# A change to a kernel

A Trainium2 kernel in Tile for eight cores. Each change is traced through the code before it is run; then its result is given, and at the end why.

## The inputs

From the reference program:

~~~python
D_MODEL = 1024
BATCH = 1
SEQ = 512
DEPTH = 1
MEM_LEN = 256
H_MEM = 4
MEM_HD = 128
MEM_WIDTH = H_MEM * MEM_HD
Q_BLOCK = 128
H_MLA = 8
MLA_NOPE = 64
MLA_ROPE = 32
MLA_V = 64
Q_LORA = 384
KV_LORA = 256
ROPE_THETA = 10000.0
MLA_WIDTH = H_MLA * MLA_V
H_FOX = 8
FOX_HD = 64
FOX_WIDTH = H_FOX * FOX_HD
MIX_WIDTH = MLA_WIDTH + FOX_WIDTH
IN_SIZES = (Q_LORA, KV_LORA, MLA_ROPE, FOX_WIDTH, FOX_WIDTH, FOX_WIDTH, H_FOX)
IN_COLS = Q_LORA + KV_LORA + MLA_ROPE + 3 * FOX_WIDTH + H_FOX
D_FF = -(-(8 * D_MODEL) // (3 * 256)) * 256
EPS = 1e-6
kernel_name = "hymba_style_mla_fox_hybrid"
_drawn_inputs = setup_float32
def setup_float32(seed: int = 0) -> dict:
    key = jax.random.key(0)
    ks = jax.random.split(key, 24)
    def dense(k, shape, fan_in):
        return jax.random.normal(k, shape, jnp.float32) * (fan_in ** -0.5)
    def gain(k, shape):
        return 1.0 + 0.02 * jax.random.normal(k, shape, jnp.float32)
    return {
        "x": jax.random.normal(ks[0], (BATCH, SEQ, D_MODEL), jnp.float32),
        "mem": jax.random.normal(ks[1], (BATCH, MEM_LEN, D_MODEL), jnp.float32),
        "mix_norm_g": gain(ks[2], (DEPTH, D_MODEL)),
        "w_in": dense(ks[3], (DEPTH, D_MODEL, IN_COLS), D_MODEL),
        "cq_norm_g": gain(ks[4], (DEPTH, Q_LORA)),
        "ckv_norm_g": gain(ks[5], (DEPTH, KV_LORA)),
        "w_uq": dense(ks[6], (DEPTH, Q_LORA, H_MLA * (MLA_NOPE + MLA_ROPE)), Q_LORA),
        "w_ukv": dense(ks[7], (DEPTH, KV_LORA, H_MLA * (MLA_NOPE + MLA_V)), KV_LORA),
        "forget_bias": jax.random.uniform(ks[8], (DEPTH, H_FOX), jnp.float32, 2.0, 6.0),
        "mla_out_g": gain(ks[9], (DEPTH, MLA_WIDTH)),
        "fox_out_g": gain(ks[10], (DEPTH, FOX_WIDTH)),
        "w_out": dense(ks[11], (DEPTH, MIX_WIDTH, D_MODEL), MIX_WIDTH),
        "mem_q_norm_g": gain(ks[12], (DEPTH, D_MODEL)),
        "mem_kv_norm_g": gain(ks[13], (DEPTH, D_MODEL)),
        "w_mq": dense(ks[14], (DEPTH, D_MODEL, MEM_WIDTH), D_MODEL),
        "w_mkv": dense(ks[15], (DEPTH, D_MODEL, 2 * MEM_WIDTH), D_MODEL),
        "w_mo": dense(ks[16], (DEPTH, MEM_WIDTH, D_MODEL), MEM_WIDTH),
        "ffn_norm_g": gain(ks[17], (DEPTH, D_MODEL)),
        "w_gate": dense(ks[18], (DEPTH, D_MODEL, D_FF), D_MODEL),
        "w_up": dense(ks[19], (DEPTH, D_MODEL, D_FF), D_MODEL),
        "w_down": dense(ks[20], (DEPTH, D_FF, D_MODEL), D_FF),
        "final_norm_g": gain(ks[21], (D_MODEL,)),
    }
def setup_float32(seed=0):
    import zlib
    import numpy as np
    out = dict(_drawn_inputs(seed))
    spreads = {}
    factors = {'cq_norm_g': 5.555,
     'ckv_norm_g': 3.524,
     'mla_out_g': 5.284,
     'fox_out_g': 5.096,
     'mem_q_norm_g': 8.0,
     'mem_kv_norm_g': 8.0,
     'ffn_norm_g': 5.162,
     'final_norm_g': 2.74}
    for name, (base, spread) in spreads.items():
        noise = np.random.default_rng([zlib.crc32(name.encode()), seed]).standard_normal(out[name].shape)
        drawn = base * np.exp(spread * noise) if base else spread * noise
        out[name] = __import__('jax').numpy.asarray(drawn.astype(out[name].dtype))
    for name, factor in factors.items():
        out[name] = (out[name] * factor).astype(out[name].dtype)
    return out
def setup_inputs():
    return {k: jnp.asarray(v).astype(jnp.bfloat16) for k, v in setup_float32(0).items()}
~~~

## The kernel

This version passes the check below. Parts that the changes do not touch are left out, as marked.

~~~python
import numpy as np
from concourse import mybir
import concourse.bass as bass
from concourse.libnrt import PhysicalAddress, get_dma_mask_from_physical, logical_to_physical_core_id
AF = mybir.ActivationFunctionType
ALU = mybir.AluOpType
AX = mybir.AxisListType
BF = mybir.dt.bfloat16
HF = mybir.dt.float16
FR = mybir.dt.float32r
F32 = mybir.dt.float32
ALL = ("core_a", "core_b", "hbm")
GROUPS = [list(range(8))]
EPS = 1e-6
def input_shard_spec():
    return {
        "w_uq": (None, None, ALL),
        "w_ukv": (None, None, ALL),
        "w_mkv": (None, None, ALL),
        "w_gate": (None, None, ALL),
        "w_up": (None, None, ALL),
        "w_down": (None, ALL, None),
    }
def _tables():
# ... lines 25 to 36 left out
    J = np.zeros((32, 32), np.float32)
# ... lines 38 to 57 left out
def kernel(tc, ins, outs):
# ... lines 59 to 73 left out
    NOSYNC = mybir.DependencyInfo(mybir.DependencyClass.NoSync, mybir.DependencyReason.DATA)
    SYNC = mybir.DependencyInfo(mybir.DependencyClass.Sync, mybir.DependencyReason.DATA)
    with tc.sbuf_pool(name="s", bufs=1) as p, tc.psum_pool(name="ps", bufs=8) as pp:
        def T(shape, name, dt=HF, tag=None):
            return p.tile(shape, dt, name=name, tag=tag or name)
        def PS(shape, name, dt=F32):
            return pp.tile(shape, dt, name=name, tag="bank")
        with tc.manual_schedule(engines={mybir.EngineType.PE, mybir.EngineType.Activation, mybir.EngineType.DVE}):
            eps = T([128, 1], "eps", F32)
            nc.vector.memset(eps[:], EPS)
            zero = T([128, 512], "zero", BF)
            nc.vector.memset(zero[:], 0.0)
            pid = nc.partition_id()
            last = {}
            def raw(inst):
                return inst if isinstance(inst, mybir.Instruction) else inst.ins
            def dep(inst, earlier, kind=NOSYNC):
                tc.add_manual_dep(raw(inst), raw(earlier).name, kind, reason="order")
            def rsq(ss, scale, name, w=1):
                r = T([128, w], name, F32)
                nc.scalar.activation(r[:], ss, AF.Ln, scale=scale, bias=eps[:])
                last["rsq"] = nc.scalar.activation(r[:], r[:], AF.Exp, scale=-0.5)
                return r
            def warm(count, src, n=512):
                w = PS([128, 512], f"warm{len(last)}_{count}")
                last[f"w{len(last)}"] = 0
                for _ in range(count):
                    nc.tensor.matmul(w[:, 0:n], src[:, 0:128], src[:, 0:n], start=True, stop=True)
            cbf = T([128, 258], "cbf", BF)
            cbf2 = T([128, 836], "cbf2", BF)
# ... lines 104 to 115 left out
            gr2 = T([24, 128], "gr2", BF)
            w_in = ins["w_in"][0].rearrange("(k p) c -> p k c", p=128)
            wC0 = T([128, 8, 128], "wC0", BF)
            wA0 = T([128, 8, 128], "wA0", BF)
            wB0 = T([128, 8, 65], "wB0", BF)
            ktab = T([128, 1024], "ktab", F32)
            nc.gpsimd.memset(wC0[:, :, 80:96], 0.0)
            QF = T([128, 512], "QF")
            KF = T([128, 512], "KF")
            nc.gpsimd.memset(QF[64:66], 1.0)
            x4 = ins["x"][0].rearrange("(i p) c -> i p c", p=128)
            nc.sync.dma_start(out=xt[:, 0], in_=x4[0])
            nc.scalar.dma_start(out=cbf[:], in_=d_bf1[:, :])
            nc.scalar.dma_start(out=xt[:, 1], in_=x4[1])
            nc.sync.dma_start(out=xt[:, 2], in_=x4[2])
            nc.scalar.dma_start(out=xt[:, 3], in_=x4[3])
            nc.sync.dma_start(out=gr[0:8, :], in_=ins["mix_norm_g"][0].rearrange("(k c) -> k c", c=128))
            nc.scalar.preload_act_table_set("natural_log_exp_and_others")
            nc.sync.dma_start(out=wC0[:, :, 0:48], in_=w_in[:, :, bass.ds(pid * 48, 48)])
# ... lines 135 to 141 left out
            wuq0 = T([128, 3, 96], "wuq0", BF)
            wukv = T([128, 2, 128], "wukv", BF)
            for w_, d_, n_ in ((wuq0, "w_uq", 3), (wukv, "w_ukv", 2)):
                nc.sync.dma_start(out=w_[:], in_=ins[d_][0].rearrange("(p j) c -> p j c", j=n_))
            mems = T([128, 256], "mems", BF)
            for n in range(4):
                nc.sync.dma_start(out=mems[n * 32:(n + 1) * 32], in_=ins["mem"][0, bass.ds(pid * 32, 32), n * 256:(n + 1) * 256])
            nc.gpsimd.dma_start(out=ktab[96:128], in_=d_kt[:, :])
            gc = T([128, 1], "gc", BF)
            nc.gpsimd.dma_start(out=gc[0:48], in_=ins["cq_norm_g"][0, bass.ds(pid * 48, 48)].unsqueeze(1))
            nc.gpsimd.dma_start(out=gc[48:80], in_=ins["ckv_norm_g"][0, bass.ds(pid * 32, 32)].unsqueeze(1))
            fb = T([128, 1], "fb", BF)
            nc.gpsimd.dma_start(out=fb[:], in_=ins["forget_bias"][0:1, bass.ds(pid, 1)].partition_broadcast(128))
            fbf = T([128, 1], "fbf", F32)
            nc.gpsimd.tensor_copy(eyef[:], identb)
            nc.gpsimd.tensor_copy(ident[:], identb)
            wmkv = T([128, 8, 128], "wmkv", BF)
            w_mkv = ins["w_mkv"][0].rearrange("(k p) c -> p k c", p=128)
            nc.sync.dma_start(out=wmkv[:, 0:4], in_=w_mkv[:, 0:4])
            grow = 8
            gidx = {"mix_norm_g": 0}
            for nm, k in (("mem_q_norm_g", 8), ("mem_kv_norm_g", 8), ("ffn_norm_g", 8)):
                gidx[nm] = grow
                nc.sync.dma_start(out=gr2[grow - 8:grow - 8 + k, :], in_=ins[nm][0].rearrange("(k c) -> k c", c=128))
                grow += k
            go = T([128, 1], "go", BF)
            nc.sync.dma_start(out=go[0:64], in_=ins["mla_out_g"][0, bass.ds(pid * 64, 64)].unsqueeze(1))
            nc.sync.dma_start(out=go[64:128], in_=ins["fox_out_g"][0, bass.ds(pid * 64, 64)].unsqueeze(1))
            G = T([128, 32], "G", BF)
            g8 = T([128, 8, 128], "g8", BF)
            warm(7, zero)
            xT = T([128, 8, 512], "xT", BF, "mB")
            ss1 = T([128, 4], "ss1", F32)
# ... lines 175 to 178 left out
            for i in range(4):
# ... lines 180 to 186 left out
                if i == 1:
                    nc.vector.tensor_copy(G[:, 0:8], gps0[:])
                    last["g8"] = nc.gpsimd.tensor_copy(g8[:], G[:, 0:8].unsqueeze(2).to_broadcast([128, 8, 128]))
                nc.scalar.activation(junk[:], xt[:, i], AF.Square, accum_out=ss1[:, i:i + 1])
            warm(1, zero)
            for k in (0, 4):
                nc.vector.tensor_tensor(out=wC[:, k:k + 4], in0=wC0[:, k:k + 4], in1=g8[:, k:k + 4], op=ALU.mult)
# ... lines 194 to 196 left out
            nc.vector.tensor_tensor(out=wB[:], in0=wB0[:], in1=g8[:, :, 0:65], op=ALU.mult)
            dep(nc.gpsimd.dma_start(out=qtab[64:128], in_=d_qt[:, :]), last["g8"])
            dep(nc.gpsimd.memset(qtab[0:64], 1.0), last["g8"])
            r1 = rsq(ss1[:], 1.0 / 1024, "r1", 4)
            dgr = T([128, 4, 128], "dgr", FR)
            nc.vector.tensor_tensor(out=dgr[:], in0=eyef[:].unsqueeze(1).to_broadcast([128, 4, 128]),
                                    in1=r1[:].unsqueeze(2).to_broadcast([128, 4, 128]), op=ALU.mult)
            eL = T([128, 4, 2], "eL", F32)
            for c, w in enumerate((384.0, 256.0)):
                nc.gpsimd.tensor_scalar(out=eL[:, :, c], in0=ss1[:], scalar1=EPS * w / 1024, scalar2=EPS * EPS * w,
                                        op0=ALU.mult, op1=ALU.add)
            dge = T([128, 4, 128], "dge", FR)
            last["dge"] = nc.gpsimd.tensor_tensor(out=dge[:], in0=eyef[:].unsqueeze(1).to_broadcast([128, 4, 128]),
                                    in1=eL[:, :, 1:2].to_broadcast([128, 4, 128]), op=ALU.mult)
            nc.scalar.copy(cfr[:], cbf2[:, 512:836])
            nc.scalar.copy(fbf[:], fb[:])
            vps = PS([128, 4, 65], "vps")
            for i in range(4):
                for k in range(8):
                    nc.tensor.matmul(vps[:, i], xT[:, k, i * 128:(i + 1) * 128], wB[:, k], start=(k == 0), stop=(k == 7))
            nc.vector.tensor_tensor(out=wA[:, :, 0:64], in0=wA0[:, :, 0:64], in1=g8[:, :, 0:64], op=ALU.mult)
            cn = T([80, 512], "cn")
            nc.vector.tensor_scalar(out=cn[:], in0=cps[0:80], scalar1=gc[0:80], scalar2=None, op0=ALU.mult)
            ecl = T([128, 5, 512], "ecl")
            with tc.collective(replica_groups=GROUPS, shared_outs=[ecl[:]], sems=1, stream="c") as cc:
                inc = 0
                for ps_, js_ in ((slice(0, 48), slice(0, 3)), (slice(48, 80), slice(3, 5))):
                    inc += cc.remote_dma_broadcast_einops(ecl[:, js_], cn[ps_], remote_sem=cc.sems[0],
                                                          repeat="R (q j) f -> S (R q) j f", sizes={"q": 16})
                trig_c = cc.last_trigger
                dep(trig_c, last["dge"])
                cc.wait_inc(cc.sems[0], inc, acquire=[ecl[:]])
            nc.vector.tensor_tensor(out=wA[:, :, 64:128], in0=wA0[:, :, 64:128], in1=g8[:, :, 64:128], op=ALU.mult)
            csq = T([80, 512], "csq", FR)
            nc.scalar.activation(csq[:], cps[0:80], AF.Square)
            Rps = PS([128, 512], "Rps")
            nc.tensor.matmul(Rps[:], ones_r, dgr[:].rearrange("p i t -> p (i t)"), start=True, stop=True)
            pps = PS([2, 512], "pps")
            z = T([128, 4], "z", F32)
            za = T([128, 4], "za", F32)
            zm = T([128, 4], "zm", F32)
            nc.vector.tensor_tensor(out=z[:], in0=vps[:, :, 64], in1=r1[:], op=ALU.mult)
            nc.vector.tensor_scalar(out=zm[:], in0=z[:], scalar1=fb[:], scalar2=0.0, op0=ALU.add, op1=ALU.min)
            nc.scalar.activation(za[:], z[:], AF.Abs, bias=fbf[:])
            nc.scalar.activation(za[:], za[:], AF.Exp, scale=-1.0)
            nc.scalar.activation(za[:], za[:], AF.Ln, bias=1.0)
            nc.scalar.copy(cf[:], cbf2[:, 0:512])
            krc = T([128, 512], "krc", FR)
            krs = T([128, 512], "krs", FR)
            lf = T([128, 4], "lf", F32)
            nc.vector.tensor_tensor(out=lf[:], in0=zm[:], in1=za[:], op=ALU.subtract)
            nc.vector.tensor_tensor(out=krc[96:128], in0=cps[96:128], in1=ktab[96:128, 0:512], op=ALU.mult)
            nc.vector.tensor_tensor(out=krs[96:128], in0=cps[96:128], in1=ktab[96:128, 512:1024], op=ALU.mult)
            qkp = PS([128, 512], "qkp")
            cump = PS([128, 4], "cump")
            for k in range(4):
                nc.tensor.matmul(qkp[:], wA[:, k], xT[:, k], start=(k == 0), stop=False)
                if k == 0:
                    nc.tensor.matmul(pps[:], selc, csq[:], start=True, stop=True)
            nc.tensor.matmul(cump[:], ntri, lf[:], start=True, stop=False)
            for k in range(4, 8):
                nc.tensor.matmul(qkp[:], wA[:, k], xT[:, k], start=False, stop=(k == 7))
                if k < 7:
                    j = k - 4
                    nc.tensor.matmul(cump[:, j + 1:4], nones, lf[:, j:j + 1].to_broadcast([128, 3 - j]), start=False, stop=(j == 2))
            wuq = T([128, 3, 128], "wuq", BF)
            dep(nc.gpsimd.tensor_copy(wuq[:, :, 0:96], wuq0[:]), trig_c)
            dep(nc.gpsimd.tensor_scalar(out=wuq[:, :, 96:112], in0=wuq0[:, :, 80:96], scalar1=-1.0, scalar2=None, op0=ALU.mult), trig_c)
            last["wuq"] = nc.gpsimd.tensor_copy(wuq[:, :, 112:128], wuq0[:, :, 64:80])
            dep(last["wuq"], trig_c)
            psum_row = T([2, 512], "psum_row", FR)
            start_loads = nc.scalar.copy(psum_row[:], pps[:])
            est = T([16, 512], "est", FR)
            with tc.collective(replica_groups=GROUPS, shared_outs=[est[:]], sems=1, stream="cs") as cc:
                inc = cc.remote_dma_broadcast_einops(est[:], psum_row[:], remote_sem=cc.sems[0],
                                                     repeat="R p f -> S (R p) f")
                trig_s = cc.last_trigger
                dep(trig_s, last["wuq"])
                cc.wait_inc(cc.sems[0], inc, acquire=[est[:]])
            R = T([128, 512], "R", F32)
            nc.scalar.copy(R[:], Rps[:])
            ssm = T([128, 1], "ssm", F32)
            nc.scalar.activation(junk[:, 0:256], mems[:], AF.Square, accum_out=ssm[:])
            mtot = PS([128, 1], "mtot")
            nc.tensor.matmul(mtot[:], mod32, ssm[:], start=True, stop=True)
            rm = rsq(mtot[:], 1.0 / 1024, "rm")
            VF = T([128, 4, 64], "VF")
            nc.vector.tensor_tensor(out=VF[:], in0=vps[:, :, 0:64], in1=r1[:].unsqueeze(2).to_broadcast([128, 4, 64]),
                                    op=ALU.mult)
            HL = T([128, 4, 2], "HL")
            nc.vector.tensor_copy(HL[:, :, 0], cump[:])
            nc.vector.tensor_tensor(out=HL[:, :, 1], in0=cump[:], in1=HL[:, :, 0], op=ALU.subtract)
            htp = PS([2, 512], "htp", HF)
            for i in range(4):
                nc.tensor.transpose(htp[:, i * 128:(i + 1) * 128], HL[:, i], ident[:])
            nc.scalar.copy(KF[64:66], htp[:])
            nc.vector.tensor_tensor(out=KF[0:64], in0=qkp[64:128], in1=R[64:128], op=ALU.mult)
            nc.vector.scalar_tensor_tensor(out=QF[0:64], in0=qkp[0:64], scalar=0.125, in1=R[0:64], op0=ALU.mult, op1=ALU.mult)
            mn = T([128, 256], "mn")
            nc.vector.tensor_scalar(out=mn[:], in0=mems[:], scalar1=rm[:], scalar2=None, op0=ALU.mult)
            qp = PS([128, 512], "qp")
            for j in range(3):
                nc.tensor.matmul(qp[:], wuq[:, j], ecl[:, j], start=(j == 0), stop=(j == 2))
            RK = T([128, 512], "RK", F32)
            rk = nc.gpsimd.tensor_copy(RK[64:128], R[64:128])
            for e_ in (last["wuq"], last["dge"], trig_s):
                dep(rk, e_)
            hist, depth = [], [4]
            def load(out_, in_, after=None):
                inst = nc.sync.dma_start(out=out_, in_=in_)
                inst = raw(inst)
                if after is not None:
                    dep(inst, after, SYNC)
                if len(hist) >= depth[0]:
                    dep(inst, hist[-depth[0]], SYNC)
                hist.append(inst)
            load(wmkv[:, 4:8], w_mkv[:, 4:8], start_loads)
            xo = T([128, 512], "xo", BF)
            for n in range(2):
                load(xo[n * 64:(n + 1) * 64, :], ins["x"][0, bass.ds(pid * 64, 64), n * 512:(n + 1) * 512], start_loads)
            wo = T([128, 2, 4, 1024], "wo", BF)
            w_out = ins["w_out"][0].rearrange("(m p j) c -> m p j c", m=2, j=4)
            for m in (1, 0):
                for j in range(4):
                    load(wo[:, m, j], w_out[m, :, j], start_loads)
            wmq = T([128, 8, 512], "wmq", BF, "mC")
            for k in range(0, 8, 2):
                load(wmq[:, k:k + 2], ins["w_mq"][0].rearrange("(k p) c -> p k c", p=128)[:, k:k + 2])
            def late_loads(trig):
                depth[0] = 3
                wmo = T([128, 4, 1024], "wmo", BF, "mD")
                for k in range(4):
                    load(wmo[:, k:k + 1], ins["w_mo"][0].rearrange("(k p) c -> p k c", p=128)[:, k:k + 1], trig)
                wg = T([128, 8, 352], "wg", BF)
                wu = T([128, 8, 352], "wu", BF)
                for k in range(0, 8, 2):
                    load(wg[:, k:k + 2], ins["w_gate"][0].rearrange("(k p) c -> p k c", p=128)[:, k:k + 2], trig)
                    load(wu[:, k:k + 2], ins["w_up"][0].rearrange("(k p) c -> p k c", p=128)[:, k:k + 2], trig)
                wd = T([128, 3, 1024], "wd", BF)
                for k in range(2):
                    load(wd[:, k:k + 1], ins["w_down"][0, k * 128:(k + 1) * 128].rearrange("(k p) c -> p k c", p=128))
                load(wd[0:96, 2], ins["w_down"][0, 256:352])
                fgb = T([128, 256], "fgb", BF)
                for n in range(4):
                    load(fgb[n * 32:(n + 1) * 32],
                         ins["final_norm_g"][n * 256:(n + 1) * 256].unsqueeze(0).partition_broadcast(32))
                pick = T([128, 2, 2, 128], "pick", BF)
                load(pick[:], d_pick[:, :].rearrange("p (h e m) -> p h e m", h=2, e=2))
                return wmo, wg, wu, wd, fgb, pick
            class Head:
                pass
            def scores(tag, qT, kT, V, scale):
                H = Head()
                H.tag, H.V, H.scale = tag, V, scale
                H.l = T([128, 4], f"l{tag}", F32)
                H.nm = T([128, 4], f"nm{tag}", F32)
                H.PT = T([128, 4, 512], f"PT{tag}")
                H.O = T([128, 4, 64], f"O{tag}")
                H.sp, H.P = [], []
                H.qT, H.kT = qT, kT
                H.op = None
                return H
            def score(H, i):
                n = (i + 1) * 128
                sp = PS([128, 512], f"sp{H.tag}{i}")
                nc.tensor.matmul(sp[:, 0:n], H.qT(i), H.kT(n), start=True, stop=False)
                nc.tensor.matmul(sp[:, i * 128:n], identb, maskneg, start=False, stop=True)
                H.sp.append(sp)
            def soft(H, i):
                n, sp, tag = (i + 1) * 128, H.sp[i], H.tag
                nc.vector.tensor_reduce(out=H.nm[:, i:i + 1], in_=sp[:, 0:n], axis=AX.X, op=ALU.max, negate=True)
                P = T([128, 512], f"P{tag}{i}")
                if H.scale is None:
                    nc.scalar.activation(P[:, 0:n], sp[:, 0:n], AF.Exp, bias=H.nm[:, i:i + 1], accum_out=H.l[:, i:i + 1])
                else:
                    nb = T([128, 1], f"nb{tag}{i}", F32)
                    nc.vector.tensor_scalar(out=nb[:], in0=H.nm[:, i:i + 1], scalar1=H.scale[:, i:i + 1], scalar2=None,
                                            op0=ALU.mult)
                    nc.scalar.activation(P[:, 0:n], sp[:, 0:n], AF.Exp, bias=nb[:], scale=H.scale[:, i:i + 1],
                                         accum_out=H.l[:, i:i + 1])
                H.P.append(P)
            def flip(H, i):
                H.tp = getattr(H, "tp", {})
                tp = PS([128, 4, 128], f"tp{H.tag}{i}", HF)
                for j in range(i + 1):
                    nc.tensor.transpose(tp[:, j], H.P[i][:, j * 128:(j + 1) * 128], ident[:])
                H.tp[i] = tp
            def unflip(H, i, act=False):
                (nc.scalar.copy if act else nc.vector.tensor_copy)(H.PT[:, 0:i + 1, i * 128:(i + 1) * 128], H.tp[i][:, 0:i + 1])
            def pv(H, i):
                if H.op is None:
                    H.op = PS([128, 4, 64], f"op{H.tag}")
                for j in range(i + 1):
                    nc.tensor.matmul(H.op[:, i], H.PT[:, j, i * 128:(i + 1) * 128], H.V[:, j], start=(j == 0), stop=(j == i))
            def finish(H):
                rl = T([128, 4], f"rl{H.tag}", F32)
                nc.vector.reciprocal(rl[:], H.l[:])
                nc.vector.tensor_tensor(out=H.O[:], in0=H.op[:], in1=rl[:].unsqueeze(2).to_broadcast([128, 4, 64]), op=ALU.mult)
            oa = T([128, 2, 2, 4, 64], "oa")
            oT = T([128, 2, 512], "oT")
            otps = {}
            def to_tokens_pe(H, m):
                ps = slice(m * 64, (m + 1) * 64)
                otp = PS([128, 512], f"otp{m}", HF)
                for i in range(4):
                    nc.tensor.transpose(otp[ps, i * 128:(i + 1) * 128], H.O[:, i], ident[:])
                otps[m] = otp
            def to_tokens_send(m):
                ps = slice(m * 64, (m + 1) * 64)
                otp = otps[m]
                nc.vector.tensor_scalar(out=oT[ps, 0], in0=otp[ps], scalar1=go[ps], scalar2=None, op0=ALU.mult)
                nc.scalar.activation(oT[ps, 1], otp[ps], AF.Square)
                for v in range(2):
                    with tc.collective(replica_groups=GROUPS, shared_outs=[oa[:, m, v]], sems=1, stream=f"o{m}{v}") as cc:
                        inc = cc.remote_dma_broadcast_einops(oa[:, m, v], oT[ps, v].rearrange("p (s t) -> p s t", s=8),
                                                             remote_sem=cc.sems[0], rearrange="R (q j) S t -> S (R q) j t",
                                                             sizes={"q": 16})
                        trig = cc.last_trigger
                        cc.wait_inc(cc.sems[0], inc, acquire=[oa[:, m, v]])
                return trig
            def out_mm(m, j0, j1, y=None):
                y = y or PS([128, 512], f"y{m}")
                for j in range(j0, j1):
                    for n in range(2):
                        nc.tensor.matmul(y[n * 64:(n + 1) * 64], oa[:, m, 0, j], wo[:, m, j, n * 512:(n + 1) * 512],
                                         start=(j == 0), stop=(j == 3))
                return y
            HF_ = scores("f", lambda i: QF[0:66, i * 128:(i + 1) * 128], lambda n: KF[0:66, 0:n], VF, None)
            score(HF_, 0)
            score(HF_, 1)
            gps1 = PS([128, 24], "gps1", BF)
            nc.tensor.transpose(gps1[:], gr2[:], identb[0:24, 0:24])
            mtp_ = PS([128, 2, 4, 32], "mtp_", HF)
            for j in range(2):
                nc.tensor.transpose(mtp_[:, j], mn[:, j * 128:(j + 1) * 128], ident[:])
            soft(HF_, 0)
            soft(HF_, 1)
            mrow = PS([64, 512], "mrow")
            nc.tensor.matmul(mrow[:], ones_r[:, 0:64], dge[:].rearrange("p i t -> p (i t)"), start=True, stop=False)
            nc.tensor.matmul(mrow[:], selkv, est[:], start=False, stop=True)
            nc.scalar.activation(RK[0:64], mrow[:], AF.Ln, scale=1.0 / 256)
            nc.scalar.activation(RK[0:64], RK[0:64], AF.Exp, scale=-0.5)
            QM = T([128, 512], "QM", FR)
            nc.vector.tensor_tensor(out=QM[:], in0=qp[:], in1=qtab[:], op=ALU.mult)
            kp = PS([128, 512], "kp")
            nc.tensor.matmul(kp[64:128], rot1, krc[96:128], start=True, stop=False)
            nc.tensor.matmul(kp[64:128], rot2, krs[96:128], start=False, stop=True)
            for j in range(2):
                nc.tensor.matmul(kp[0:64], wukv[:, j, 0:64], ecl[:, 3 + j], start=(j == 0), stop=(j == 1))
            nc.vector.tensor_copy(G[:, 8:32], gps1[:])
            mT = T([128, 4, 2, 32], "mT")
            gm = G[:, gidx["mem_kv_norm_g"]:gidx["mem_kv_norm_g"] + 8].rearrange("p (n j) -> p j n", j=2).unsqueeze(3)
            nc.vector.tensor_tensor(out=mT[:].rearrange("p n j t -> p j n t"), in0=mtp_[:],
                                    in1=gm.to_broadcast([128, 2, 4, 32]), op=ALU.mult)
            em = T([128, 8, 8, 32], "em")
            with tc.collective(replica_groups=GROUPS, shared_outs=[em[:]], sems=1, stream="em") as cc:
                inc = cc.remote_dma_broadcast_einops(em[:].rearrange("p r k t -> p r (k t)"),
                                                     mT[:].rearrange("p n j t -> p (n j t)"),
                                                     remote_sem=cc.sems[0], repeat="R p f -> S p R f")
                cc.wait_inc(cc.sems[0], inc, acquire=[em[:]])
            score(HF_, 2)
            flip(HF_, 0)
            flip(HF_, 1)
            unflip(HF_, 0)
            unflip(HF_, 1)
            mcol = PS([128, 4, 2], "mcol")
            for i in range(4):
                nc.tensor.matmul(mcol[:, i], est[:, i * 128:(i + 1) * 128], sel16, start=True, stop=True)
            score(HF_, 3)
            KM = T([128, 512], "KM", FR)
            nc.vector.tensor_tensor(out=KM[:], in0=kp[:], in1=RK[:], op=ALU.mult)
            rcc = T([128, 4, 2], "rcc", F32)
            nc.vector.tensor_tensor(out=rcc[:], in0=mcol[:], in1=eL[:], op=ALU.add)
            for c, w in enumerate((384.0, 256.0)):
                nc.scalar.activation(rcc[:, :, c], rcc[:, :, c], AF.Ln, scale=1.0 / w)
            nc.scalar.activation(rcc[:], rcc[:], AF.Exp, scale=-0.5)
            soft(HF_, 2)
            scq = T([128, 4], "scq", F32)
            nc.vector.tensor_scalar(out=scq[:], in0=rcc[:, :, 0], scalar1=sc_mla, scalar2=None, op0=ALU.mult)
            VM = T([128, 4, 64], "VM")
            HM = scores("m", lambda i: QM[:, i * 128:(i + 1) * 128], lambda n: KM[:, 0:n], VM, scq)
            score(HM, 0)
            score(HM, 1)
            soft(HF_, 3)
            soft(HM, 0)
            score(HM, 2)
            flip(HF_, 2)
            flip(HF_, 3)
            vp = PS([128, 4, 64], "vp")
            for i in range(4):
                for j in range(2):
                    nc.tensor.matmul(vp[:, i], ecl[:, 3 + j, i * 128:(i + 1) * 128], wukv[:, j, 64:128],
                                     start=(j == 0), stop=(j == 1))
            soft(HM, 1)
            unflip(HF_, 2, True)
            unflip(HF_, 3, True)
            pv(HF_, 0)
            pv(HF_, 1)
            score(HM, 3)
            kvp = PS([128, 256], "kvp")
            for k in range(8):
                nc.tensor.matmul(kvp[:], wmkv[:, k], em[:, :, k, :], start=(k == 0), stop=(k == 7))
            pv(HF_, 2)
            pv(HF_, 3)
            soft(HM, 2)
            kvm = T([128, 256], "kvm")
            nc.scalar.copy(kvm[:], kvp[:])
            ekv = T([128, 8, 256], "ekv")
            with tc.collective(replica_groups=GROUPS, shared_outs=[ekv[:]], sems=1, stream="kv") as cc:
                inc = cc.remote_dma_broadcast_einops(ekv[:], kvm[:], remote_sem=cc.sems[0], repeat="R p f -> S p R f")
                cc.wait_inc(cc.sems[0], inc, acquire=[ekv[:]])
            soft(HM, 3)
            flip(HM, 0)
            flip(HM, 1)
            finish(HF_)
            to_tokens_pe(HF_, 1)
            unflip(HM, 0)
            unflip(HM, 1)
            flip(HM, 2)
            unflip(HM, 2, True)
            nc.vector.tensor_tensor(out=VM[:], in0=vp[:], in1=rcc[:, :, 1:2].to_broadcast([128, 4, 64]), op=ALU.mult)
            to_tokens_send(1)
            flip(HM, 3)
            unflip(HM, 3)
            warm(3, zero)
            pv(HM, 0)
            pv(HM, 1)
            pv(HM, 2)
            pv(HM, 3)
            warm(1, zero)
            finish(HM)
            to_tokens_pe(HM, 0)
            y1 = out_mm(1, 0, 4)
            trig_o = to_tokens_send(0)
            wmo, wg, wu, wd, fgb, pick = late_loads(trig_o)
            def out_stat(m):
                sop = PS([128, 1], f"sop{m}")
                for j in range(4):
                    for n in range(2):
                        nc.tensor.matmul(sop[n * 64:(n + 1) * 64], oa[:, m, 1, j], oneb, start=(j == 0), stop=(j == 3))
                return rsq(sop[:], 1.0 / 512, f"ro{m}")
            def out_add(y, ro, res, d):
                nc.vector.scalar_tensor_tensor(out=d, in0=y, scalar=ro[:], in1=res, op0=ALU.mult, op1=ALU.add)
            ro1 = out_stat(1)
            def own_rstd(src, name):
                junk_ = T([128, 512], name + "_sq")
                ss = T([128, 1], name + "_ss", F32)
                nc.scalar.activation(junk_[:], src, AF.Square, accum_out=ss[:])
                tot = PS([128, 1], name + "_tot")
                nc.tensor.matmul(tot[:], pairm, ss[:], start=True, stop=True)
                return rsq(tot[:], 1.0 / 1024, name + "_r")
            def own_transpose_pe(src_bf, rhs, name):
                tp = PS([128, 4, 2, 64], name + "_tp")
                for j in range(4):
                    nc.tensor.matmul(tp[:, j], src_bf[:, j * 128:(j + 1) * 128], rhs, start=True, stop=True)
                return tp
            def own_transpose_gain(tp, gname, name):
                hT = T([128, 4, 2, 64], name + "_T")
                g = G[:, gidx[gname]:gidx[gname] + 8].rearrange("p (n j) -> p j n", n=2).unsqueeze(3)
                nc.vector.tensor_tensor(out=hT[:], in0=tp[:], in1=g.to_broadcast([128, 4, 2, 64]), op=ALU.mult)
                return hT
            t1 = T([128, 512], "t1", F32)
            h1 = T([128, 512], "h1", F32)
            h1b = T([128, 512], "h1b")
            out_add(y1[:], ro1, xo[:], t1[:])
            warm(2, zero)
            y0 = out_mm(0, 0, 2)
            ro0 = out_stat(0)
            out_mm(0, 2, 4, y0)
            warm(2, zero)
            for c in range(2):
                cs = slice(c * 256, (c + 1) * 256)
                out_add(y0[:, cs], ro0, t1[:, cs], h1b[:, cs])
            hT = T([128, 4, 2, 64], "hT")
            gq = G[:, gidx["mem_q_norm_g"]:gidx["mem_q_norm_g"] + 8].rearrange("p (n j) -> p j n", n=2).unsqueeze(3)
            for c in range(2):
                tp2 = PS([128, 2, 2, 64], f"tp2{c}")
                for j in range(2):
                    nc.tensor.matmul(tp2[:, j], h1b[:, c * 256 + j * 128:c * 256 + j * 128 + 128], ident[:], start=True, stop=True)
                nc.vector.tensor_tensor(out=hT[:, 2 * c:2 * c + 2], in0=tp2[:],
                                        in1=gq[:, 2 * c:2 * c + 2].to_broadcast([128, 2, 2, 64]), op=ALU.mult)
            vtp = PS([128, 4, 2, 128], "vtp", HF)
            for h in range(4):
                for m in range(2):
                    nc.tensor.transpose(vtp[:, h, m], ekv[:, 2 * h + 1, m * 128:(m + 1) * 128], ident[:])
            out_add(y0[:], ro0, t1[:], h1[:])
            mqp = PS([128, 4, 64], "mqp")
            for h in range(4):
                for kt in (0, 1, 4, 5, 2, 3, 6, 7):
                    nc.tensor.matmul(mqp[:, h], wmq[:, kt, h * 128:(h + 1) * 128], hT[:, kt % 4, kt // 4],
                                     start=(kt == 0), stop=(kt == 7))
            mq = T([128, 4, 64], "mq")
            nc.vector.tensor_copy(mq[:], mqp[:])
            r2 = own_rstd(h1b[:], "n2")
            r2s = T([128, 1], "r2s", F32)
            nc.vector.tensor_scalar(out=r2s[:], in0=r2[:], scalar1=128.0 ** -0.5, scalar2=None, op0=ALU.mult)
            Vm = T([128, 4, 2, 128], "Vm")
            msp = [PS([128, 256], f"msp{hh}") for hh in range(2)]
            for hh in range(2):
                for hp in range(2):
                    nc.tensor.matmul(msp[hh][hp * 64:(hp + 1) * 64], mq[:, hp * 2 + hh], ekv[:, 2 * (hp * 2 + hh)],
                                     start=True, stop=True)
            mnm = T([128, 2], "mnm", F32)
            mb = T([128, 2], "mb", F32)
            mP = T([128, 2, 256], "mP")
            ml = T([128, 2], "ml", F32)
            mrl = T([128, 2], "mrl", F32)
            mPn = T([128, 2, 256], "mPn")
            for hh in range(2):
                nc.vector.tensor_reduce(out=mnm[:, hh:hh + 1], in_=msp[hh][:], axis=AX.X, op=ALU.max, negate=True)
                nc.vector.tensor_scalar(out=mb[:, hh:hh + 1], in0=mnm[:, hh:hh + 1], scalar1=r2s[:], scalar2=None, op0=ALU.mult)
                nc.scalar.activation(mP[:, hh], msp[hh][:], AF.Exp, scale=r2s[:], bias=mb[:, hh:hh + 1],
                                     accum_out=ml[:, hh:hh + 1])
            nc.scalar.copy(Vm[:], vtp[:])
            warm(6, zero)
            mPT = T([128, 2, 2, 128], "mPT")
            mtp = [PS([128, 2, 128], f"mtp{hh}", HF) for hh in range(2)]
# ... lines 614 to 626 left out
            nc.vector.tensor_copy(mo[:], mop[:])
            warm(1, zero)
            h2p = [PS([128, 256], f"h2p{c}") for c in range(2)]
            h2b = T([128, 512], "h2b")
# ... lines 631 to 637 left out
            for c in range(2):
                cs = slice(c * 256, (c + 1) * 256)
                nc.vector.tensor_tensor(out=h2b[:, cs], in0=h2p[c][:], in1=h1[:, cs], op=ALU.add)
                nc.scalar.activation(sq3[:, cs], h2b[:, cs], AF.Square, accum_out=ss3[:, c:c + 1])
            warm(2, zero)
            tot3 = PS([128, 1], "tot3")
            for c in range(2):
                nc.tensor.matmul(tot3[:], pairm, ss3[:, c:c + 1], start=(c == 0), stop=(c == 1))
            r3 = rsq(tot3[:], 1.0 / 1024, "r3")
            warm(2, zero)
            dep(nc.scalar.preload_act_table_set("silu_and_others"), last["rsq"])
            dg3 = T([128, 128], "dg3")
# ... lines 650 to 654 left out
            for th, n in ((0, 0), (0, 1), (1, None)):
                ns, ks = (slice(0, 2), slice(0, 8)) if n is None else (slice(n, n + 1), slice(n * 4, n * 4 + 4))
                nn = ns.stop - ns.start
                nc.vector.tensor_tensor(out=fT[:, th, ns].rearrange("p n j t -> p j n t"), in0=tp3[:, :, ns, th * 32:(th + 1) * 32],
                                        in1=gf[:, :, ns].to_broadcast([128, 4, nn, 32]), op=ALU.mult)
                with tc.collective(replica_groups=GROUPS, shared_outs=[efs[:, th, :, ks]], sems=1, stream=f"f{th}{n}") as cc:
                    inc = cc.remote_dma_broadcast_einops(
# ... lines 662 to 664 left out
                    cc.wait_inc(cc.sems[0], inc, acquire=[efs[:, th, :, ks]])
            warm(5, zero)
            MW = [(0, 128), (128, 128), (256, 96)]
            a = T([128, 3, 2, 256], "a", BF)
            dTs = T([128, 2, 2, 4, 256], "dT", BF, "mB")
            ers = T([128, 2, 2, 8, 4, 32], "er", BF, "mC")
            eo = T([128, 2, 8, 256], "eo", BF, "mA")
            dep(nc.gpsimd.memset(eo[:], 0.0), trig_f, SYNC)
            fo = T([128, 2, 256], "fo", BF)
            sj = T([128, 2, 256], "sj")
            ss4 = T([128, 2], "ss4", F32)
            hps = {}
            def gate_up(th, m):
                o, w = MW[m]
                gu = PS([128, 2, 256], f"gu{th}{m}")
                for v, wt in enumerate((wg, wu)):
                    for k in range(8):
                        nc.tensor.matmul(gu[0:w, v], wt[:, k, o:o + w], efs[:, th, :, k, :], start=(k == 0), stop=(k == 7))
                sg = T([128, 256], f"sg{th}{m}")
                last["silu"] = nc.scalar.activation(sg[0:w], gu[0:w, 0], AF.Silu)
                nc.vector.tensor_tensor(out=a[0:w, m, th], in0=gu[0:w, 1], in1=sg[0:w], op=ALU.mult)
# ... lines 686 to 706 left out
            def residual(th, g):
                if g == 0:
                    hps[th] = PS([128, 2, 128], f"h3p{th}")
                for e in range(2):
                    nc.tensor.matmul(hps[th][:, g], pick[:, th, e], h2b[:, e * 256 + g * 128:e * 256 + g * 128 + 128],
                                     start=(e == 0), stop=False)
            def reduce(th, g):
                for r in range(8):
                    nc.tensor.matmul(hps[th][:, g], ers[:, th, g, r].rearrange("p b t -> p (b t)"), identb,
                                     start=False, stop=(r == 7))
            def square(th):
                nc.scalar.activation(sj[:, th], hps[th][:].rearrange("p g f -> p (g f)"), AF.Square, accum_out=ss4[:, th:th + 1])
            def emit(th):
                tot = PS([128, 1], f"tot4{th}")
                nc.tensor.matmul(tot[:], mod32, ss4[:, th:th + 1], start=True, stop=True)
                return rsq(tot[:], 1.0 / 1024, f"r4{th}")
            def emit_norm(th, r4):
                inst = nc.vector.scalar_tensor_tensor(out=fo[:, th], in0=hps[th][:].rearrange("p g f -> p (g f)"), scalar=r4[:],
                                                      in1=fgb[:], op0=ALU.mult, op1=ALU.mult)
                if th == 0:
                    dep(inst, last["trig_r"], SYNC)
# ... lines 728 to 763 left out
            residual(1, 1)
            warm(3, zero)
            reduce(1, 1)
            square(1)
# ... lines 768 to 770 left out
~~~

## The check

Each version is built for the chip and then run in the instruction-level simulator with its race detector on. The run must end, and the outputs must be finite and agree with the reference within bounds. A version can fail by a data race, a semaphore race, a deadlock, NaN or inf, wrong values, a read of memory that it has not written, or a refusal by the build. The simulator fills memory that was never written with NaN and refuses most reads of bytes that still belong to an earlier tile. Tile gives a tile its slot at its first write; tiles of one tag take their slots in the order in which the code first writes them, while other ready work may be reordered; a deadlock over slots is found when the kernel is built. The race detector takes semaphore waits and drains, with what follows from them, as order. Queue order serves between TensorE's matmuls and transposes, except in the row-tile case below; on another engine it does not order a compute instruction's write after an earlier compute instruction's read, whatever the distance. It also counts as data races, when nothing orders them, two engines on one PSUM bank and 32-partition quadrant, reads included; two matmuls from different row tiles of one tiling mode into one bank and quadrant; and two Pool instructions in which different Q7 cores both read or both write the same 16 partitions, the cores being counted from each operand's start partition. A wait on an engine's compute instruction covers its earlier compute instructions. Most reads of SBUF or PSUM bytes last written under another tensor's name are refused, padding included.

## Change 1, to the kernel above

~~~diff
--- before.py
+++ after.py
@@ -301,7 +301,7 @@
             rk = nc.gpsimd.tensor_copy(RK[64:128], R[64:128])
             for e_ in (last["wuq"], last["dge"], trig_s):
                 dep(rk, e_)
-            hist, depth = [], [4]
+            hist, depth = [], [3]
             def load(out_, in_, after=None):
                 inst = nc.sync.dma_start(out=out_, in_=in_)
                 inst = raw(inst)
@@ -320,10 +320,12 @@
                 for j in range(4):
                     load(wo[:, m, j], w_out[m, :, j], start_loads)
             wmq = T([128, 8, 512], "wmq", BF, "mC")
-            for k in range(0, 8, 2):
-                load(wmq[:, k:k + 2], ins["w_mq"][0].rearrange("(k p) c -> p k c", p=128)[:, k:k + 2])
+            w_mq = ins["w_mq"][0].rearrange("(k p) c -> p k c", p=128)
+            for k in (0, 2):
+                load(wmq[:, k:k + 2], w_mq[:, k:k + 2])
             def late_loads(trig):
-                depth[0] = 3
+                for k in (4, 6):
+                    load(wmq[:, k:k + 2], w_mq[:, k:k + 2], trig)
                 wmo = T([128, 4, 1024], "wmo", BF, "mD")
                 for k in range(4):
                     load(wmo[:, k:k + 1], ins["w_mo"][0].rearrange("(k p) c -> p k c", p=128)[:, k:k + 1], trig)
@@ -457,12 +459,17 @@
             score(HF_, 2)
             flip(HF_, 0)
             flip(HF_, 1)
-            unflip(HF_, 0)
-            unflip(HF_, 1)
+            unflip(HF_, 0, True)
+            unflip(HF_, 1, True)
             mcol = PS([128, 4, 2], "mcol")
             for i in range(4):
                 nc.tensor.matmul(mcol[:, i], est[:, i * 128:(i + 1) * 128], sel16, start=True, stop=True)
             score(HF_, 3)
+            vp = PS([128, 4, 64], "vp")
+            for i in range(4):
+                for j in range(2):
+                    nc.tensor.matmul(vp[:, i], ecl[:, 3 + j, i * 128:(i + 1) * 128], wukv[:, j, 64:128],
+                                     start=(j == 0), stop=(j == 1))
             KM = T([128, 512], "KM", FR)
             nc.vector.tensor_tensor(out=KM[:], in0=kp[:], in1=RK[:], op=ALU.mult)
             rcc = T([128, 4, 2], "rcc", F32)
@@ -470,55 +477,48 @@
             for c, w in enumerate((384.0, 256.0)):
                 nc.scalar.activation(rcc[:, :, c], rcc[:, :, c], AF.Ln, scale=1.0 / w)
             nc.scalar.activation(rcc[:], rcc[:], AF.Exp, scale=-0.5)
+            VM = T([128, 4, 64], "VM")
             soft(HF_, 2)
             scq = T([128, 4], "scq", F32)
             nc.vector.tensor_scalar(out=scq[:], in0=rcc[:, :, 0], scalar1=sc_mla, scalar2=None, op0=ALU.mult)
-            VM = T([128, 4, 64], "VM")
             HM = scores("m", lambda i: QM[:, i * 128:(i + 1) * 128], lambda n: KM[:, 0:n], VM, scq)
-            score(HM, 0)
-            score(HM, 1)
+            for i in range(4):
+                score(HM, i)
             soft(HF_, 3)
             soft(HM, 0)
-            score(HM, 2)
+            soft(HM, 1)
+            nc.vector.tensor_tensor(out=VM[:], in0=vp[:], in1=rcc[:, :, 1:2].to_broadcast([128, 4, 64]), op=ALU.mult)
             flip(HF_, 2)
-            flip(HF_, 3)
-            vp = PS([128, 4, 64], "vp")
-            for i in range(4):
-                for j in range(2):
-                    nc.tensor.matmul(vp[:, i], ecl[:, 3 + j, i * 128:(i + 1) * 128], wukv[:, j, 64:128],
-                                     start=(j == 0), stop=(j == 1))
-            soft(HM, 1)
-            unflip(HF_, 2, True)
-            unflip(HF_, 3, True)
-            pv(HF_, 0)
-            pv(HF_, 1)
-            score(HM, 3)
             kvp = PS([128, 256], "kvp")
             for k in range(8):
                 nc.tensor.matmul(kvp[:], wmkv[:, k], em[:, :, k, :], start=(k == 0), stop=(k == 7))
-            pv(HF_, 2)
-            pv(HF_, 3)
-            soft(HM, 2)
+            flip(HF_, 3)
             kvm = T([128, 256], "kvm")
             nc.scalar.copy(kvm[:], kvp[:])
             ekv = T([128, 8, 256], "ekv")
             with tc.collective(replica_groups=GROUPS, shared_outs=[ekv[:]], sems=1, stream="kv") as cc:
                 inc = cc.remote_dma_broadcast_einops(ekv[:], kvm[:], remote_sem=cc.sems[0], repeat="R p f -> S p R f")
                 cc.wait_inc(cc.sems[0], inc, acquire=[ekv[:]])
+            pv(HF_, 0)
+            pv(HF_, 1)
+            soft(HM, 2)
             soft(HM, 3)
+            unflip(HF_, 2)
+            unflip(HF_, 3)
             flip(HM, 0)
             flip(HM, 1)
+            pv(HF_, 2)
+            pv(HF_, 3)
+            flip(HM, 2)
+            unflip(HM, 2, True)
+            flip(HM, 3)
             finish(HF_)
-            to_tokens_pe(HF_, 1)
             unflip(HM, 0)
             unflip(HM, 1)
-            flip(HM, 2)
-            unflip(HM, 2, True)
-            nc.vector.tensor_tensor(out=VM[:], in0=vp[:], in1=rcc[:, :, 1:2].to_broadcast([128, 4, 64]), op=ALU.mult)
+            to_tokens_pe(HF_, 1)
+            unflip(HM, 3)
             to_tokens_send(1)
-            flip(HM, 3)
-            unflip(HM, 3)
-            warm(3, zero)
+            warm(1, zero)
             pv(HM, 0)
             pv(HM, 1)
             pv(HM, 2)
~~~

### Trace

1. The diff, hunk by hunk.
   - `hist, depth = [], [3]`: SP loads chain to the third load back from the start, not the fourth.
   - `wmq` (tag mC): slices 0:2 and 2:4 load early; slices 4:6 and 6:8 load inside `late_loads`, with a SYNC dep on `trig`. `depth[0] = 3` goes.
   - `unflip(HF_, 0/1)` move from DVE to ACT.
   - `vp` (tag bank) is written after `score(HF_, 3)`.
   - `VM` is allocated earlier and computed after `soft(HM, 1)`. All four `score(HM, i)` run together.
   - `kvp` lies between `flip(HF_, 2)` and `flip(HF_, 3)`. The kv collective comes before `pv(HF_, 0)`.
   - `unflip(HF_, 2/3)` move to DVE. The HM flips, `finish(HF_)`, `to_tokens_pe` and `unflip(HM, 3)` are reordered. `warm(3)` becomes `warm(1)`.

2. Loads. `hist` in order: wmkv, xo0, xo1, eight wo, wmq 0:2, wmq 2:4. That is 13 entries. The first three have no history dep; the fourth, wo[1,0], depends on hist[-3] = wmkv. The late wmq 4:6 depends on hist[-3], the last wo load, and on `trig_o`; wmq 6:8 depends on wmq 0:2; the first wmo depends on wmq 2:4. Every edge points backward, so these edges form no cycle.

3. Are all eight k slices of `wmq` written before `mqp` reads them? 0:2 and 2:4 early, 4:6 and 6:8 late: eight slices. `late_loads(trig_o)` stands before the `mqp` loop that reads `wmq[:, kt, ...]`, so the reads see recorded writes. `w_mq` is bound before the call. The name `wmq` is one tile over all four loads, first written at the same place as before, and `ers` takes tag mC only after `mqp` in the text.

4. Can the late loads wait on something that waits on them? `trig_o` is the last trigger of `to_tokens_send(0)`, which needs `oT[0:64]`, hence otp0, `finish(HM)` and `pv(HM, 3)`. None of these reads wmq. The PE reaches `mqp` after `out_mm(0, ...)`, which itself needs that collective. There is no cycle.

5. The bank tag has 8 slots. PE first-write order in the new code: spf0, spf1, gps1, mtp_, mrow, kp, spf2, tpf0, tpf1, mcol, spf3, vp, spm0, spm1, spm2, spm3, tpf2, kvp, tpf3, opf, tpm0, tpm1, tpm2, tpm3, otp1, warm, opm.
   ACT order: exp f0, exp f1, Ln and Exp of mrow, unflip f0, unflip f1, Ln/Ln/Exp of rcc, exp f2, f3, m0, m1, kvm copy, exp m2, m3, unflip m2, Square of otp1.
   DVE order: max f0, f1, QM, G, mT, KM, rcc add, max f2, scq, max f3, m0, m1 (each m with its nb), VM, max m2, m3, unflip f2, f3, finish f, unflip m0, m1, m3, oT.

6. Early slots. At spf2 the possible live set is qp, spf0, spf1, gps1, mtp_, mrow, kp, spf2: eight, with htp released by the ACT copy to `KF[64:66]`, ahead of everything here. tpf0 needs P f0, so exp f0 has run and spf0 is free. tpf1 similarly frees spf1. At mcol, spf3 and vp the set is at most kp, spf2, tpf0, tpf1, mcol, spf3, vp plus mrow, eight; qp, gps1 and mtp_ go through DVE instructions that need nothing later on PE.

7. Does moving unflip f0/f1 onto ACT before the rcc logarithms block something? ACT waits for tpf0 and tpf1. The PE writes them after mrow, kp and spf2, which wait on est, krc, ecl and KF/QF. None needs a later ACT instruction. Then mcol is written with no need of rcc. The chain moves forward.

8. Middle slots, the four HM scores. spm0 reads KM, so kp is free: spf2, tpf0, tpf1, mcol, spf3, vp, spm0 make 7; spm1 makes 8. spm2 needs a release: tpf0 goes by ACT unflip, which needs only tpf0 itself. spm3 needs another: tpf1 or mcol; mcol is read by the DVE rcc add, which follows KM. After both, spf2, spf3, vp, spm0 to spm3 are 7.
   tpf2 reads P f2, so spf2 has gone: 7. kvp: spf3, vp, spm0..3, tpf2, kvp is 8. tpf3 reads P f3, so spf3 is free: vp, spm0..3, tpf2, kvp, tpf3, 8 again.

9. Does opf, the ninth, find a release? Candidates are vp (DVE VM, after max m1), spm0 (ACT exp m0) and kvp (ACT copy). The maxima of m0 and m1 need spm0 and spm1, already written before opf; exp m0 needs nb and scq. No candidate reads opf. This tightest point clears.

10. Last slots. tpm0 needs P m0. `pv(HF_, 2)` waits for DVE unflip f2, behind max m3, which reads spm3, long written. tpm2 and tpm3 follow exp m2 and m3. ACT's kvm copy before exp m2 needs kvp, a PE write ahead of opf and waiting on the em collective, whose inputs are mtp_ and G. After those: opf, tpm0..3, otp1, warm, opm is 8 at worst, with all spm slots freed. otp1 needs `finish(HF_)`, which needs opf only. The unflips of m0 and m1 stand ahead on DVE of oT and need only written tiles.

11. Reads against writes in the text. `pv(HF_, 0)` and `pv(HF_, 1)` follow unflips 0 and 1; `pv(HF_, 2)` and `pv(HF_, 3)` follow unflips 2 and 3; all HM unflips (0, 1, 2, 3) precede `pv(HM, 0)`. VM is written after the Exp over `rcc` and after vp. `to_tokens_pe(HF_, 1)` follows `finish(HF_)`. `to_tokens_send(1)` follows otp1. No tile is read under its name before its write.

12. Operands. ACT reading fp16 PSUM `tp` is allowed: the Trainium skill's PSUM page gives ScalarE and VectorE reads of any dtype at element alignment. Both write `H.PT` in SBUF; the column blocks i*128 are disjoint between ACT's (0, 1) and DVE's (2, 3). VM has one PSUM input.

13. Bank conflicts. Could ACT and DVE meet in one bank? Each tp tile has one reader engine. An sp tile is read by DVE's max, then by ACT's exp through nm or nb, a data dependency. op is written by PE for i = 0..3 and read only by finish. vp holds four groups in one bank, each closed before the next starts; a later `start` clears bits and not data, as the PSUM page says, so finished sums survive.

14. Collectives. Text order c, cs, em, kv, o10, o11, o00, o01 is unchanged, each with its own semaphore. ekv is a fresh tile. kvm depends only on kvp. kv now starts sooner relative to pv, but nothing it sends depends on pv. The warm names use `len(last)`, which grows with every call, so the name stays unique.

15. Weighing. Nothing found leads to failure. The riskiest spot is the ninth bank demand at opf and the four scores in a row; it is closed by ACT's unflips and exps and DVE's VM, none of which waits on the tile being placed. Arithmetic is the same per tile, so values should agree with the reference. The forecast is a pass, the remaining doubt being slot placement in the build.

Verdict before the run: it passes the check (chance of passing: 88 in 100).

### Result

The version passed the check.

## Why change 1 passed

A near version was refused by the build:

~~~text
ValueError: I-480 (InstTensorTensor): ins[0], tensor 'vp_463', is in PSUM, which the Pool engine (nc.gpsimd) cannot read or write, and the compiler refuses it. Issue this instruction on nc.vector or nc.scalar, or give it a tensor in SBUF
~~~

From that version to this one:

~~~diff
--- before.py
+++ after.py
@@ -479,5 +479,4 @@
             nc.scalar.activation(rcc[:], rcc[:], AF.Exp, scale=-0.5)
             VM = T([128, 4, 64], "VM")
-            nc.gpsimd.tensor_tensor(out=VM[:], in0=vp[:], in1=rcc[:, :, 1:2].to_broadcast([128, 4, 64]), op=ALU.mult)
             soft(HF_, 2)
             scq = T([128, 4], "scq", F32)
@@ -489,4 +488,5 @@
             soft(HM, 0)
             soft(HM, 1)
+            nc.vector.tensor_tensor(out=VM[:], in0=vp[:], in1=rcc[:, :, 1:2].to_broadcast([128, 4, 64]), op=ALU.mult)
             flip(HF_, 2)
             kvp = PS([128, 256], "kvp")
~~~

The riskiest operand in the moved code is `vp`, a PSUM tile that becomes the values `VM`. This version computes `nc.vector.tensor_tensor(out=VM[:], in0=vp[:], in1=rcc[:, :, 1:2]...)` after `soft(HM, 1)`. VectorE may read PSUM, `vp` is its only PSUM input, and `rcc` and `VM` lie in SBUF.

The near version put the same multiplication on `nc.gpsimd`, just before `soft(HF_, 2)`. The build stopped there: `ins[0], tensor 'vp_463', is in PSUM, which the Pool engine (nc.gpsimd) cannot read or write`. The deciding rule is that GpSimd has no access to PSUM. The message states it and so does the Trainium skill's PSUM page; the two agree.

The change also moves many first writes of the eight `bank` slots. The tightest points are the four scores in a row and `opf` after `tpf3`. ACT's unflips of `tpf0` and `tpf1` and DVE's add over `mcol` free slots for the scores. For `opf`, DVE's `VM` line can free `vp`, ACT's exp can free `spm0`, and the `kvm` copy can free `kvp`. None of these waits for `opf`. The new late `wmq` loads wait on `trig_o` and on earlier loads only, and nothing that leads to `trig_o` reads `wmq`.

On a chip. No chip run of this version is shown, and a pass in the simulator leaves that open.

The trace in hindsight. The forecast was right. Step 12 decided the operand question: it named ScalarE and VectorE as readers of PSUM and gave `VM` one PSUM input, though without saying that Pool would be refused. Steps 8 and 9 closed the slot risk.

Step 10 is false where it says `finish(HF_)` "needs opf only": it also runs `nc.vector.reciprocal(rl[:], H.l[:])`, so it needs the four sums that ACT's exps of f0 to f3 write through `accum_out`. Those exps stand before the exp of m0 on ACT, so the conclusion holds.

Step 4 is loose where it says that `out_mm(0, ...)` needs "that collective". `trig_o` belongs to the second send of `to_tokens_send(0)`, stream o01, which fills `oa[:, 0, 1]` for `out_stat(0)`. `out_mm(0, ...)` reads `oa[:, 0, 0]`, which o00 fills. Neither path reads `wmq`, so there is still no cycle.

The pass settles the doubt left in step 15, slot placement in the build. No step rested on left-out lines.

To carry over. When elementwise work on a matmul result is moved between engines or along the schedule, check for each operand that the issuing engine can reach its memory: GpSimd can neither read nor write PSUM. Then recount the shared PSUM slots at each moved first write.
